# A change to a kernel

A Trainium2 kernel in raw Bass. Each change is traced through the code before it is run; then its result is given, and at the end why.

## The inputs

From the reference program:

~~~python
D_MODEL = 2048
BATCH = 1
SEQ = 512
DEPTH = 1
DEC_BATCH = 8
DEC_SEQ = 4
PAST_LEN = 2048
PAGE_SIZE = 128
HEAD_DIM = 128
A_WIDTH = D_MODEL // 2
B_WIDTH = D_MODEL // 4
C_WIDTH = D_MODEL - A_WIDTH - B_WIDTH
MIX_WIDTH = A_WIDTH + B_WIDTH + C_WIDTH
A_HEADS = A_WIDTH // HEAD_DIM
A_KV_HEADS = A_HEADS // 4
A_GROUP = A_HEADS // A_KV_HEADS
CMP_LEN = 32
CMP_STRIDE = 16
CMP_HIDDEN = 2 * HEAD_DIM
SLC_LEN = 64
SLC_TOP = 16
WINDOW = 512
FORCE_SCORE = 1e6
POOL_WINDOWS = (2, 4, 8, 16)
B_GROUPS = len(POOL_WINDOWS)
B_GROUP_DIM = B_WIDTH // B_GROUPS
POOL_BUF = max(POOL_WINDOWS) - 1
C_HEADS = C_WIDTH // HEAD_DIM
IDX_HEADS = 4
IDX_DIM = 64
IDX_TOPK_MAX = 256
N_BUCKETS = 32
MAX_DISTANCE = 128
BIAS_HEADS = A_HEADS + C_HEADS
Q_BLOCK = 128
EPS = 1e-6
IN_SIZES = (A_WIDTH, 6 * A_KV_HEADS * HEAD_DIM, 3 * A_HEADS, A_WIDTH,
            B_WIDTH, B_WIDTH,
            C_WIDTH, 2 * HEAD_DIM, IDX_HEADS * IDX_DIM, IDX_DIM, IDX_HEADS, C_WIDTH)
~~~

The reference program's inputs, by name, type and shape:

~~~text
x_prompt: float32 [1, 512, 2048]
x_sample: float32 [8, 4, 2048]
cache_a_kv: float32 [1, 160, 128, 4, 2, 128]
cache_c_kv: float32 [1, 160, 128, 2, 128]
cache_c_kidx: float32 [1, 160, 128, 64]
state_a_win: float32 [1, 8, 512, 2, 2, 128]
state_b_pool: float32 [1, 8, 15, 512]
page_table: int32 [8, 16]
c_prompt: float32 [1, 2048]
c_sample: float32 [8, 2048]
rel_bias: float32 [32, 12]
norm_g: float32 [1, 2048]
w_ada: float32 [1, 2048, 6144]
b_ada: float32 [1, 6144]
w_in: float32 [1, 2048, 6236]
w_out: float32 [1, 2048, 2048]
a_qnorm: float32 [1, 128]
a_knorm: float32 [1, 3, 128]
a_cmp_pe: float32 [1, 2, 32, 128]
a_cmp_w1: float32 [1, 2, 4096, 256]
a_cmp_b1: float32 [1, 2, 256]
a_cmp_w2: float32 [1, 2, 256, 128]
a_cmp_b2: float32 [1, 2, 128]
b_pool_w: float32 [1, 4, 128, 128]
b_scale: float32 [1, 512]
c_qnorm: float32 [1, 128]
c_knorm: float32 [1, 128]
~~~

## The kernel

This version passes the check below. Parts that the changes do not touch are left out, as marked.

~~~python
from contextlib import ExitStack
import math
import numpy as np
import concourse.bass as bass
from concourse import mybir
F32 = mybir.dt.float32
F32R = mybir.dt.float32r
I32 = mybir.dt.int32
ACT = mybir.ActivationFunctionType
ALU = mybir.AluOpType
AX = mybir.AxisListType
P = 128
D = 2048
KD = D // P
T = 512
QT = T // P
DB, DT = 8, 4
TS = DB * DT
TT = T + TS
HALF = TT // 2
PAST, PAGE = 2048, 128
NPG = PAST // PAGE
NPOOL = 5 * DB * NPG // 4
HD = 128
AH, KVH, G = 8, 2, 4
CH = 4
IH, ID = 4, 64
WIN = 512
NB_, MAXD = 32, 128
LS = PAST + TS
NCS = (PAST + DT) // 16 - 1
NCP = T // 16 - 1
NSB = 33
# ... lines 34 to 39 stand in the diff
NEG = -1e30
FLOOR = -1e29
MARK = -3e38
FORCE = 1e6
SCALE = HD ** -0.5
XOFF = PAST + DT - 1
# ... lines 46 to 48 left out
SX = 2052
C_AQ, C_AKV, C_GATE, C_ASIL, C_BIN, C_BSIL = 0, 1024, 2560, 2584, 3608, 4120
C_CQ, C_CKV, C_IQ, C_IK, C_IW, C_CSIL = 4632, 5144, 5400, 5656, 5720, 5724
CW = 256
# ... lines 53 to 121 left out
        self.eng, self.sem, self.n = eng, sem, 0
# ... lines 123 to 128 left out
    def link(self, ins):
        self(ins)
        self.wait()
def build(nc, I, O):
# ... lines 133 to 135 left out
    with ExitStack() as ctx:
# ... lines 137 to 141 left out
        def sb(name, rows, words, dt=F32, at=None):
            where = top[0] if at is None else at
            words_r = -(-words // 8) * 8
            t = nc.alloc_sbuf_tensor_at(name, [rows, words], dt, offset=where)
            if at is None:
                top[0] += 4 * words_r
                assert top[0] <= 229344, (name, top[0])
            return t
        def region(start):
            pos = [start]
            def place(name, rows, words, dt=F32):
                t = sb(name, rows, words, dt, at=pos[0])
                pos[0] += 4 * (-(-words // 8) * 8)
                assert pos[0] <= 229344, (name, pos[0])
                return t
            return place, pos
# ... lines 158 to 181 left out
        mask_at = top[0]
# ... lines 183 to 186 left out
        st = sb("st", P, 64)
        b1e = sb("b1e", P, 4)
        mix = sb("mix", P, KD * TT)
        base_free = top[0]
# ... lines 191 to 201 left out
        big0 = dpos[0]
# ... lines 203 to 224 left out
        PIECE = KD // 2 * CW
        pw_at = [(hw_at[2], hw_at[2] + 4 * PIECE), (hw_at[0], hw_at[0] + 4 * PIECE),
                 (base_free, base_free + 4 * PIECE), (base_free + 4 * AH * T, b_at)]
        pw_raw = [sb(f"pw_raw{i}", P, PIECE, at=a) for i, (a, _) in enumerate(pw_at)]
        pw_lo = [sb(f"pw_lo{i}", P, PIECE, F32R, at=a) for i, (a, _) in enumerate(pw_at)]
        pw_hi = [sb(f"pw_hi{i}", P, PIECE, F32R, at=a) for i, (_, a) in enumerate(pw_at)]
        assert PIECE <= CH * T and PIECE <= 4 * (16 + T) and 2 * PIECE <= AH * T
        sq = ext("sq", P, TT)
        spart = sb("spart", P, CW, at=epos[0] - 4 * TT + 4 * 144)
# ... lines 234 to 237 left out
        assert 1400 <= 2 * TS + 2 * TT + T
        pmix = sb("pmix", P, TT, at=big_end + 4 * (2 * TS + 2 * TT + T + 4 * (16 + T) + 4 * DB * 20))
        tmp, tp = region(big0)
        prw = tmp("prw", TS, 1024)
        pq, _ = region(iq_at)
# ... lines 243 to 245 left out
        w2P = sb("w2P", P, 2 * 2 * P, at=ik_at)
        assert 256 + 256 + 192 <= 2 * TT and 512 <= T
        w1c = [sb(f"w1c{i}", P, 4 * 256, at=base_free + 4096 * i) for i in range(4)]
        att, apos = region(tp[0])
        bias = att("bias", P, 12 * T)
# ... lines 251 to 264 stand in the diff
        wrkE = sb("wrkE", P, LS, at=b_at)
        assert LS <= 4 * (16 + T) and NIX * 4 * ID <= AH * T and 4 * 512 <= CH * T and 2 * 512 <= 2 * TT
        first, fpos = region(base_free - 4 * KD * TT)
        QW = 12 * 256
        w1hi, w1lo, w1S = [], [], []
        for i in range(4):
            at = big0 if i == 0 else base_free - 4 * KD * TT + 8 * QW * (i - 1)
            w1hi.append(sb(f"w1hi{i}", P, QW, F32R, at=at))
            w1lo.append(sb(f"w1lo{i}", P, QW, F32R, at=at + 4 * QW))
            w1S.append(sb(f"w1S{i}", P, QW, at=at + 4 * QW))
# ... lines 275 to 278 left out
        wa = [sb(f"wa{i}", P, AQ, at=(big0 + 8 * QW, wa_at)[i]) for i in range(2)]
        mpart = sb("mpart", P, AW, at=big0 + 8 * QW + 4 * AQ)
        assert 8 * QW + 4 * AQ + 4 * AW == 4 * KD * TT
        ohr = sb("ohr", NB_ + 1, XL, at=big0 + 8 * QW)
        btmp = sb("btmp", 12, XL, at=wa_at)
        xq = sb("xq", P, D // 2, at=mask_at)
# ... lines 285 to 290 left out
        assert fpos[0] <= big0
        second, _ = region(big0 + 4 * KD * TT)
        odd = [second(f"xnat{4 + i}", P, 4 * 256) for i in range(4)]
        xnat = [second(f"xnat{i}", P, 4 * 256) for i in range(4)] + odd
        xat = big0 + 4 * KD * TT
# ... lines 296 to 299 left out
        xrow = [sb(f"xrow{i}", P, D, at=xat + 4 * 4096 + 4 * D * i) for i in range(2)]
        w2S = second("w2S", P, 2 * 2 * P)
        kcb.append(second("kcb1", P, 256))
        xh = [second(f"xh{i}", P, 3 * 4 * P, F32R) for i in range(2)]
        xl_at = [xat + 8 * 4096 + 2048 + 1024 + 2 * 6144 + 6144 * i for i in range(2)]
# ... lines 305 to 328 stand in the diff
        wo_lo = [sb(f"wo_lo{i}", P, KD * CW, F32R, at=base_free + 4 * KD * CW * i) for i in range(3)]
        wo_hi = [ou(f"wo_hi{i}", P, KD * CW, F32R) for i in range(2)]
        mix_hi = ou("mix_hi", P, KD * TT, F32R)
        mix_lo = sb("mix_lo", P, KD * TT, F32R, at=base_free - 4 * KD * TT)
        yT = [ou(f"yT{i}", P, TT) for i in range(4)]
        xres = [ou(f"xres{i}", P, 5 * CW) for i in range(2)]
        yrow = [ou(f"yrow{i}", P, 5 * CW) for i in range(2)]
        ident = con[:, K_ID:K_ID + P]
        ones = con[:, K_ONE:K_ONE + P]
        bank = [ctx.enter_context(nc.psum_tensor(f"bank{i}", [P, 512], F32)) for i in range(8)]
# ... lines 339 to 341 left out
        d_smp = nc.dram_tensor("bias_sample", (3, 16, SX), F32).ap()
        d_sel = nc.dram_tensor("selection", (P, LS), F32).ap()
        d_cmp = nc.dram_tensor("compressed", (2, P, DB * KVH * P), F32).ap()
# ... lines 345 to 349 left out
        ph_pe, ph_act, ph_dve, ph_pool = (sem(n) for n in ("ph_pe", "ph_act", "ph_dve", "ph_pool"))
# ... lines 351 to 388 left out
        q_ps = sem("q_ps")
        q_s = sem("q_s")
# ... lines 391 to 395 left out
        q_o = sem("q_o")
# ... lines 397 to 399 left out
        kb_in = [sem(f"kb_in{i}") for i in range(4)]
# ... lines 401 to 404 left out
        kb_mm = sem("kb_mm")
# ... lines 406 to 408 left out
        kv_out, kv_in = [sem(f"kv_out{i}") for i in range(2)], sem("kv_in")
# ... lines 410 to 425 left out
        mx_in, mxc_in, mxb_in = sem("mx_in"), sem("mxc_in"), sem("mxb_in")
        sb_in = sem("sb_in")
        vr_in = [sem(f"vr_in{i}") for i in range(NVR)]
        kk_in = [sem(f"kk_in{i}") for i in range(4)]
        wv_in = sem("wv_in")
        vh_in = [sem(f"vh_in{i}") for i in range(2)]
        pv_b = sem("pv_b")
        pv_c, pv_s = sem("pv_c"), sem("pv_s")
        un_ps = sem("un_ps")
        un_s = sem("un_s")
# ... lines 436 to 494 left out
        for z, (c, _, _) in enumerate(pieces):
# ... lines 496 to 500 left out
        def piece(tiles, z):
            c, _, nk = pieces[z]
# ... lines 503 to 523 left out
        assert max(ix_slot) < J0
        early_rounds = [j for j in range(J0 + 10, njobs) if j < normT[0] or (j in normT and (j - normT[0]) % 3 != 2)]
        assert len(early_rounds) == EARLY_ROUNDS
        units = [("A", i, h) for i in range(QT) for h in range(AH)] + [("C", i, h) for i in range(QT) for h in range(CH)]
        NUA = QT * AH
        sblocks = []
        for u in range(2):
            sblocks += [(u, "win", b, f) for f in range(2) for b in range(4 * u, 4 * u + 4)]
            sblocks += [(u, "slc", b, f) for f in range(8) for b in range(4 * u, 4 * u + 4)]
        sblocks += [(2, "c", b, f) for f in range(4) for e in range(2) for b in range(e, DB, 2)]
        NDMA = {"win": 1, "slc": 2, "c": 4}
        IXB = (0, 2, 4, 6, 1, 3, 5, 7)
        kkneed, kc_ = [], [0] * 4
        for n, (_, kind, _, _) in enumerate(sblocks):
            kc_[n % NKR // 2] += 16 * NDMA[kind]
            kkneed.append(kc_[n % NKR // 2])
# ... lines 540 to 546 stand in the diff
            elif m < 20:
                vneed.append((vh_in[m // 2 % 2], 16 * NPG))
            else:
                vneed.append((kb_in[m - 20], 512 + 16 * NPG))
        NBLK = (40, 40, 32)
        FIRSTB = (0, 40, 80)
        STEPS = (("head", 0), ("body", 0), ("head", 1), ("turn", 0), ("body", 1), ("head", 2), ("turn", 1), ("body", 2), ("turn", 2))
        def blocks_of(step, u):
            f = FIRSTB[u]
            return range(f, f + 8) if step == "head" else range(f + 8, f + NBLK[u])
        def pgroups(u):
            t = [(sS[:, i * P:(i + 1) * P], P) for i in range(16)] + [(sS[:, PAST:LS], TS)]
# ... lines 559 to 562 left out
        for step, u in STEPS:
# ... lines 564 to 570 left out
        for step, u in STEPS:
# ... lines 572 to 579 left out
        def pages_of(eng, regs):
            held = [None]
            def page(b, i):
# ... lines 583 to 590 left out
        def row_page(eng, page, g, x):
            kv, b, t, i = g // DB, g % DB, x // 4, x % 4
            r = page(b, x)
            eng.dma_start(xnat[(4 * g + t) % 8][32 * i:32 * i + 32, :].rearrange("p (l x) -> p l x", l=4),
                          ca[bass.ds(r, 1), :, kv, :, :].rearrange("a (p l) h c -> (a p) l (h c)", l=4)).then_inc(xn_in[g % 2], 16)
        def key_block(eng, regs, n):
            _, kind, b, f = sblocks[n]
            slot, s = kn[n % NKR], kk_in[n % NKR // 2]
# ... lines 599 to 601 left out
            elif kind == "slc":
                for i, r in enumerate(block_pages(eng, regs, b, 2 * f, 2)):
                    eng.dma_start(slot[:, i * 256:(i + 1) * 256], ca[bass.ds(r, 1), :, 2, :, :].rearrange("a p h c -> (a p) (h c)")).then_inc(s, 16)
            else:
                for i, r in enumerate(block_pages(eng, regs, b, 4 * f, 4)):
                    eng.dma_start(slot[:, i * P:(i + 1) * P], cc[bass.ds(r, 1), :, 0, :].rearrange("a p c -> (a p) c")).then_inc(s, 16)
        cki = I["cache_c_kidx"].rearrange("l n p c -> (l n) p c")
        def indexer_keys(eng, page, n):
# ... lines 610 to 612 left out
            for i in range(4):
                r = page(b, 4 * q + i)
                eng.dma_start(ixn[n % NIX][:, i * ID:(i + 1) * ID], cki[bass.ds(r, 1), :, :].rearrange("a p c -> (a p) c")).then_inc(kb_in[n // 4 % 4], 16)
        def values(eng, page, m):
            if NVR <= m < 20:
# ... lines 618 to 625 stand in the diff
                    r = page(m // 2, 8 * (m % 2) + i)
                    eng.dma_start(slot[:, i * 256:(i + 1) * 256], ca[bass.ds(r, 1), :, 3, :, :].rearrange("a p h c -> (a p) (h c)")).then_inc(s, 16)
            else:
                for i in range(NPG):
                    r = page(m - 16, i)
                    eng.dma_start(slot[:, i * P:(i + 1) * P], cc[bass.ds(r, 1), :, 1, :].rearrange("a p c -> (a p) c")).then_inc(s, 16)
        def bc(ap, n):
            return ap.unsqueeze(2).broadcast_to([ap.shape[0], ap.shape[1], n])
        def after(eng, n):
            eng.wait_ge(ph_pe, n)
            eng.wait_ge(ph_act, n)
            eng.wait_ge(ph_dve, n)
            if n == 3:
                eng.wait_ge(ph_pool, 1)
# ... lines 640 to 692 left out
        def take_p(eng, copy, u, gi, gt, src, s):
            if u >= 1:
                eng.wait_ge(pv_b, 8 * u)
# ... lines 696 to 704 left out
        def take_k(eng, copy, n, gt, s):
            eng.wait_ge(kb_tr, gt + 1)
            if n >= NKT:
                eng.wait_ge(kb_mm, 32 + n - NKT + 1)
            copy(kT[n % NKT][:, :], bank[5 + gt % 2][:, :]).then_inc(s, 1)
        def unit_exps(eng, A, u, when):
# ... lines 711 to 714 left out
            else:
                eng.wait_ge(un_s, u + 1)
                A(sS[:, :], sS[:, :], ACT.Exp, bias=us[:, 6:7], accum_out=us[:, 10:11]).then_inc(un_e, 1)
        def early(v, V, u, link, ttr):
            v.wait_ge(un_ps, 2 * u + 1)
# ... lines 720 to 731 left out
        def select(v, V, u, link):
# ... lines 733 to 738 left out
            link(V.tensor_tensor(t, at[1], at[2], ALU.add))
            link(V.tensor_tensor(t, t, at[3], ALU.add))
            link(V.scalar_tensor_tensor(out=t, in0=t, scalar=2.0, in1=at[0], op0=ALU.mult, op1=ALU.add))
            link(V.tensor_tensor(t, t, at[4], ALU.add))
            link(V.tensor_tensor(t, t, con[:, K_FB:K_FB + NSB], ALU.max))
            for _ in range(TOPB // 8):
                link(V.max(us[:, 24:32], t))
                link(V.match_replace(t, us[:, 24:32], t, MARK))
            link(V.tensor_scalar(bmask[:, 0:NSB], t, MARK, NEG, ALU.not_equal, ALU.mult))
            link(V.tensor_scalar(sC[:, 0:NCS], sC[:, 0:NCS], gateS[:, u:u + 1], None, ALU.mult))
            link(V.tensor_scalar(sW[:, :], sW[:, :], us[:, 13:14], gateS[:, 4 + u:5 + u], ALU.mult, ALU.mult))
# ... lines 750 to 756 stand in the diff
                link(V.tensor_tensor(s3, s3, bc(bmask[:, 0:32], 64), ALU.add))
                link(V.tensor_reduce(us[:, 2:3], sS[:, :], AX.X, ALU.max))
            else:
                link(ttr(sS[:, :], sS[:, :], wrk[:, :], us[:, 2:3]))
            V.tensor_scalar(us[:, 6:7], us[:, 2:3], -1.0, None, ALU.mult).then_inc(un_s, 1)
# ... lines 762 to 766 left out
            V.tensor_scalar(sS[:, :], sS[:, :], us[:, 14:15], None, ALU.mult).then_inc(un_p, 1)
        out_split = [("w", 0)] + [("mix", k) for k in range(KD)] + [("w", nb) for nb in range(1, KD)]
        def out_views(kind, n):
# ... lines 770 to 772 left out
            return [v3(x, "p (k n) -> p k n", n=CW)[:, :, cols] for x in (wo[c % 3], wo_hi[c % 2], wo_lo[c % 3])]
# ... lines 774 to 792 left out
        def _(sp):
# ... lines 794 to 799 left out
            page = pages_of(sp, regs)
# ... lines 801 to 882 left out
            for i in range(QT):
                o = T - P * (i + 1)
                sp.dma_start(b3[:, :, o:o + P], bass.AP(d_rep.tensor, d_rep.offset + 127 + o, [[12 * TXL - 1, P], [TXL, 12], [1, P]])).then_inc(at_sem[i], 16)
                if i == 0:
                    sp.dma_start(mix3[:, 0:8, :], dm[:, 0:8, :]).then_inc(mx_in, 16)
# ... lines 888 to 891 left out
            after(sp, 2)
            for kv in range(2):
                sp.wait_ge(kv_out[kv], 16 * 8)
            for kv in range(2):
                sp.dma_start((kc, vc)[kv][:, :], d_cmp[kv]).then_inc(kv_in, 16)
            sp.wait_ge(iqh_in, 32)
# ... lines 898 to 904 stand in the diff
                    if n >= NKR:
                        if n % 4 >= 2:
# ... lines 907 to 926 stand in the diff
                if c >= 3:
                    sp.wait_ge(y_ps, 2 * (c - 2))
                elif c == 0:
                    sp.wait_ge(kb_tr, kb_gt[len(sblocks) - 1] + 1)
                sp.dma_start(v3(wo[c % 3], "p (k n) -> p k n", n=CW), wout[:, :, c * CW:(c + 1) * CW]).then_inc(wo_in[c % 3], 16)
                if c >= 2:
                    sp.wait_ge(y_fin, 4 * (c - 1))
                elif c == 0:
                    after(sp, 4)
                x5, cols = v3(xres[c % 2], "p (i d) -> p i d", i=5), slice(c * CW, (c + 1) * CW)
# ... lines 937 to 939 left out
        def _(pool):
# ... lines 941 to 955 left out
            for t in range(DT):
                pool.dma_start(d_smp.rearrange("u (t g) x -> t u g x", t=DT)[t], bass.AP(d_rows.tensor, d_rows.offset + 3 - t, [[4 * XL, 3], [XL, 4], [1, SX]])).then_inc(b_dma, 16)
# ... lines 958 to 976 left out
            for g in range(16):
# ... lines 978 to 982 left out
                pool.dma_start(d_cmp[kv][:, b * CW:(b + 1) * CW], kcb[g % 2][:, :]).then_inc(kv_out[g % 2], 16)
# ... lines 984 to 997 left out
            page = pages_of(pool, [pool.alloc_register(f"value_page{i}") for i in range(NPG)])
            comp = {"kcmp": 0, "vcmp": 1, "kslc": 2, "vslc": 3}
            for j, (kind, b, t, c) in enumerate(jobs):
# ... lines 1001 to 1022 left out
                if j in staged:
# ... lines 1024 to 1034 left out
                    else:
                        for b in range(DB):
                            out(O["a_win_s"][0, b, WIN - DT:WIN, 0].rearrange("t h c -> t (h c)"), s[DT * b:DT * b + DT, :], si if b == 0 else None)
                else:
                    pool.wait_ge(m_free, j + 1)
                    v = 0 if kind == "vslc" else 1
                    src = vnat3[:, t, v * CW:(v + 1) * CW] if t < QT else vN[:, v * CW:(v + 1) * CW]
# ... lines 1042 to 1045 left out
                    else:
                        for b in range(DB):
                            out(O["a_win_s"][0, b, WIN - DT:WIN, 1].rearrange("t h c -> t (h c)"), vN[DT * b:DT * b + DT, CW:2 * CW])
            pool.wait_ge(pl_c, 2)
            out(O["b_pool_p"][0, 0], prw[1:16, 0:512])
            for b in range(DB):
                out(O["b_pool_s"][0, b, 11:15, :], prw[DT * b:DT * b + DT, 512:1024])
            for i in range(4):
# ... lines 1054 to 1061 stand in the diff
            for c in range(D // CW):
                pool.wait_ge(y_fin, 4 * (c + 1))
                pool.dma_start(oy[:, :, c * CW:(c + 1) * CW], v3(yrow[c % 2], "p (i d) -> p i d", i=5)[:, 0:QT, :]).then_inc(y_out, 16)
                pool.dma_start(oys[:, c * CW:(c + 1) * CW], v3(yrow[c % 2], "p (i d) -> p i d", i=5)[0:TS, QT, :]).then_inc(y_out, 16)
                pool.wait_ge(y_out, 32 * (c + 1))
        @block.tensor
        def _(pe):
# ... lines 1069 to 1137 left out
            def row_turn(x):
                p, h = x // 2, x % 2
                g, l = p // 4, p % 4
                if l == 0 and h == 0:
                    pe.wait_ge(xn_in[g % 2], 16 * NPG * (g // 2 + 1))
# ... lines 1143 to 1228 left out
            def hook(j):
# ... lines 1230 to 1270 left out
                if j in ix_slot:
                    s = ix_slot[j]
                    if s[0] == "dots":
                        _, i, h, n = s
# ... lines 1275 to 1279 left out
            def ix_turn(n):
                if n % 4 == 0:
                    pe.wait_ge(kb_in[n // 4 % 4], 256 * (n // 16 + 1))
# ... lines 1283 to 1287 left out
            def ix_mm(n0):
# ... lines 1289 to 1292 left out
                for n in range(n0, n0 + 4):
                    b = IXB[n % 8]
                    r = 32 * (b // 2)
                    mm(bank[6][r:r + 32, :], zi[:, b * 32:(b + 1) * 32], ixT[n % 4][:, :], start=(n % 8 < 4), stop=(n % 8 >= 4),
                       tile_position=(0, r)).then_inc(kb_mm, 1)
# ... lines 1298 to 1452 left out
            def qk(u):
                grp, i, h = units[u]
                nk = P * (i + 1)
                if u >= 1:
                    pe.wait_ge(q_s, u)
                if grp == "A":
# ... lines 1459 to 1462 left out
                    mm(bank[1][:, 0:nk], q, kwinT[:, k * T:k * T + nk], start=True, stop=True).then_inc(q_ps, 1)
                else:
                    mm(bank[0][:, 0:nk], cqT3[:, h, i * P:(i + 1) * P], ckT[:, 0:nk], start=True, stop=True).then_inc(q_ps, 1)
            def turn_p(u):
# ... lines 1467 to 1470 left out
                if u >= 1:
                    pe.wait_ge(q_ta, u)
                    pe.wait_ge(q_td, min(u, NUA))
# ... lines 1474 to 1481 left out
            def pv(u):
                grp, i, h = units[u]
                pe.wait_ge(q_ta, u + 1)
                pe.wait_ge(q_td, min(u + 1, NUA))
# ... lines 1486 to 1502 left out
                last.then_inc(q_o, 1)
# ... lines 1504 to 1516 left out
            def kb(n):
                nonlocal gt
                u, kind, b, f = sblocks[n]
                pe.wait_ge(kk_in[n % NKR // 2], kkneed[n])
# ... lines 1521 to 1526 left out
            def kmm(n0):
                turn_taken(pe, kb_gt[n0 + 3])
                for k in range(2):
                    for n in range(n0, n0 + 4):
# ... lines 1531 to 1535 left out
                        elif k == 1:
                            r = 32 * (b // 2)
                            last = mm(bank[f][r:r + 32, :], zq[:, 512 + 32 * b:512 + 32 * b + 32], kT[n % NKT][:, :],
                                      start=(b % 2 == 0), stop=(b % 2 == 1), tile_position=(0, r))
                        if k == 1:
                            last.then_inc(kb_mm, 1)
            def pv_tiles(o, cols, products):
                n = len(products)
                for x, (tile, rows, v_, wait, used) in enumerate(products):
# ... lines 1545 to 1547 left out
                    last = mm(o[r:r + 32, :], pT[0:rows, tile * P + cols:tile * P + cols + 32], v_, start=(x < 4), stop=(x >= n - 4), tile_position=(0, r))
                    if used:
                        last.then_inc(pv_b, 1)
            def pv(u, x):
                if x == 0 and u >= 1:
                    pe.wait_ge(un_x, u)
                if u < 2 and x % 2 == 1:
                    b = x // 2
                    pe.wait_ge(pv_c, 4 * u + b + 1)
                    for k in range(KVH):
                        last = mm(bank[7][:, 32 * b + 16 * k:32 * b + 16 * k + 16], opart[:, k * P:(k + 1) * P], con[:, K_SEL + 16 * k:K_SEL + 16 * k + 16], start=True, stop=True)
                    if b == 3:
                        last.then_inc(pv_s, 1)
                elif u < 2:
                    b = x // 2
                    if x == 0:
# ... lines 1564 to 1570 stand in the diff
                    pv_tiles(bank[7][:, P:P + CW], 32 * b, products)
                else:
                    if x >= 2:
                        pe.wait_ge(pv_c, 8 + x - 1)
                    m = 16 + x
                    products = [(16, TS, cvN[:, :], vneed[m], False)]
                    products += [(i, P, (vr[m % NVR] if m < 20 else vx[m - 20])[:, i * P:(i + 1) * P], None, i == NPG - 1) for i in range(NPG)]
                    pv_tiles(bank[x % 2][:, 0:P], 32 * (x // 2), products)
# ... lines 1579 to 1583 left out
            for step, u in STEPS:
                if step == "turn":
                    pe.wait_ge(un_p, u + 1)
                    for src in pgroups(u):
                        kturn(gt)
                        for i, (t, rows) in enumerate(src):
# ... lines 1590 to 1603 left out
                for n in ns:
                    kb(n)
                    y = n - ns[0] + 1
                    if y == 6 and step == "head" and u >= 1:
                        pe.wait_ge(un_s, u)
# ... lines 1609 to 1618 left out
                if u < 2:
# ... lines 1620 to 1622 left out
                    if (step, u) == ("head", 0):
                        pe.wait_ge(kv_in, 48)
# ... lines 1625 to 1633 left out
                    last.then_inc(un_ps, 1)
                elif step == "body":
                    mm(bank[4][:, 0:TS], qf[:, :], ksN[:, 4 * TS:5 * TS], start=True, stop=True).then_inc(un_ps, 1)
# ... lines 1637 to 1648 left out
            for nb in range(KD):
# ... lines 1650 to 1652 left out
                _, wh, wl = out_views("w", nb)
# ... lines 1654 to 1666 left out
        def _(act):
# ... lines 1668 to 1676 left out
            page = pages_of(act, [act.alloc_register(f"row_page{i}") for i in range(NPG)])
# ... lines 1678 to 1687 left out
            def square_half(x):
                w = width(x // 2)
                act.wait_ge(s_x[0], 16 * (x + 1))
                A(xq[0:w, :], xq[0:w, :], ACT.Square, accum_out=st[0:w, x:x + 1]).then_inc(x_std, 1)
            def take_step(m):
# ... lines 1693 to 1702 left out
                else:
                    act.copy(pesum[i][:, :], bank[6][:, 0:CW]).then_inc(item_ev, 1)
# ... lines 1705 to 1709 left out
            def round_rows(p):
                if p >= 2:
                    act.wait_ge(x_used, p - 1)
                for h in range(2):
                    act.wait_ge(xn_tr, 2 * p + h + 1)
                    y, _, _, odd_ = chunks_of(2 * p + h)
# ... lines 1716 to 1757 left out
            for p in range(NPOS + 4):
# ... lines 1759 to 1776 left out
                for at in range(3):
                    if at == 1 and p in SQ_AT:
                        square_half(SQ_AT[p])
                    if at == 1 and p == RSTD_AT:
                        act.wait_ge(x_n, 1)
                        A(st[:, 24:29], st[:, 16:21], ACT.Sqrt, scale=1.0 / D, bias=eps).then_inc(x_std, 1)
# ... lines 1783 to 1793 left out
            def hook(j):
# ... lines 1795 to 1817 left out
                if j in ix_slot and ix_slot[j][0] == "dots":
                    _, i, h, n = ix_slot[j]
# ... lines 1820 to 1823 left out
            def ix_relu(f):
# ... lines 1825 to 1828 left out
                if f < 4:
                    act.wait_ge(kb_mm, 8 * (f + 1))
# ... lines 1831 to 1858 left out
            for j, (kind, b, t, c) in enumerate(jobs):
# ... lines 1860 to 1863 left out
                if 1 <= jj <= 8:
                    for n in range(4 * jj - 4, 4 * jj):
                        act.wait_ge(kb_tr, n + 1)
                        if n >= 4:
                            act.wait_ge(kb_mm, n - 3)
# ... lines 1869 to 1895 left out
                if j in rownorm:
# ... lines 1897 to 1905 left out
                    A(st[0:w, o + 2:o + 2 + nh], st[0:w, o:o + nh], ACT.Sqrt, scale=1.0 / HD, bias=con[0:w, K_EPS:K_EPS + 1]).then_inc(r_std, 1)
# ... lines 1907 to 1937 left out
            def exps(u):
# ... lines 1939 to 1941 left out
                act.wait_ge(q_s, u + 1)
# ... lines 1943 to 1946 left out
            def take_slc(u):
                grp, i, h = units[u]
                act.wait_ge(q_t, u + 1)
                if u >= 2:
                    act.wait_ge(q_o, u - 1)
# ... lines 1952 to 1960 left out
            def partial(u, x):
                if u < 2:
                    act.wait_ge(pv_b, 8 * u + 2 * x + 2)
                    act.copy(opart[:, :], bank[7][:, P:P + CW]).then_inc(pv_c, 1)
                else:
                    act.wait_ge(pv_b, 16 + x + 1)
# ... lines 1967 to 1996 left out
            for kind, n in out_split:
# ... lines 1998 to 2002 left out
                whole, hi, _ = out_views(kind, n)
                act.copy(hi, whole).then_inc(oh_a, 1)
        @block.vector
        def _(v):
# ... lines 2007 to 2027 left out
            def scale_x(t):
                w = width(t)
                v.wait_ge(s_x[t % 2], 16 * (t // 2 + 1) + (160 if t % 2 == 0 else 0))
                V.tensor_scalar(xrow[t % 2][0:w, :], xrow[t % 2][0:w, :], st[0:w, 32 + t:33 + t], None, ALU.mult).then_inc(x_n, 1)
            def sum_taps(kv, i):
                v.wait_ge(w1q_in[i], 16 * (kv + 1 + (i == 1)))
                V.tensor_tensor(w1S[i][:, 2048:3072], w1S[i][:, 0:1024], w1S[i][:, 1024:2048], ALU.add).then_inc(w1s_p, 1)
# ... lines 2035 to 2057 left out
            def modulate():
                v.wait_ge(x_ev, 4 * QT)
                for k in range(0, KD, 2):
                    V.tensor_scalar(hT3[:, k, 0:T], hT3[:, k, 0:T], asc3[:, k, 0:1], mod3[:, k, 0:1], ALU.mult, ALU.add).then_inc(h_ready, 1)
                v.wait_ge(x_ev, 4 * (QT + 1))
                for q in range(4):
                    o = hT3[:, 4 * q:4 * q + 4, T:TT].rearrange("p k (b t) -> p k b t", t=DT)
                    link(V.tensor_tensor(o, o, asc3[:, 4 * q:4 * q + 4, 1:9].unsqueeze(3).broadcast_to([P, 4, DB, DT]), ALU.mult))
                    V.tensor_tensor(o, o, mod3[:, 4 * q:4 * q + 4, 1:9].unsqueeze(3).broadcast_to([P, 4, DB, DT]), ALU.add).then_inc(h_ready, 1)
# ... lines 2067 to 2080 left out
            for p in range(NPOS + 4):
                g = p // 4 - 1
                if g >= 0 and p % 4 == 0:
# ... lines 2084 to 2092 left out
                    V.tensor_tensor(hraw[:, 0:256], mb[:, 0:256], hraw[:, 0:256], ALU.add).then_inc(hr_ok, 1)
# ... lines 2094 to 2107 left out
                if g >= DB and p % 4 == 2:
                    v.wait_ge(kc_ps, g + 1)
                    v.wait_ge(kv_out[g % 2], 16 * (g // 2))
                    V.tensor_tensor(v3(kcb[g % 2], "p (h c) -> p h c", h=2)[0:NCS], bank[4][0:NCS, 0:256].rearrange("p (h c) -> p h c", h=2),
                                    gk[0:NCS, 3 * P:4 * P].unsqueeze(1).broadcast_to([NCS, 2, P]), ALU.add).then_inc(kc_ok, 1)
                for at in range(3):
                    if at == 1 and p in SCALE_AT:
                        scale_x(SCALE_AT[p])
                    if at == 1 and p == RSTD_AT:
                        v.wait_ge(x_std, 2 * (QT + 1))
                        V.tensor_tensor(st[:, 16:21], st[:, 0:10:2], st[:, 1:10:2], ALU.add).then_inc(x_n, 1)
# ... lines 2119 to 2198 left out
            for j, (kind, b, t, c) in enumerate(jobs):
# ... lines 2200 to 2226 left out
                if j in ix_slot:
# ... lines 2228 to 2230 left out
                    if s[0] == "dots":
                        _, i, h, n = s
                        v.wait_ge(ixp_r, n + 1)
                        wi = iwP[:, 4 * i + h:4 * i + h + 1]
                        if h == 0:
                            link(V.tensor_scalar(wk[:, 0:nk], rs[:, 0:nk], wi, None, ALU.mult))
                            V.tensor_tensor(wk[:, P * i:nk], wk[:, P * i:nk], con[:, K_DIAG:K_DIAG + P], ALU.add).then_inc(ixp_a, 1)
                        else:
                            V.scalar_tensor_tensor(out=wk[:, 0:nk], in0=rs[:, 0:nk], scalar=wi, in1=wk[:, 0:nk], op0=ALU.mult, op1=ALU.add).then_inc(ixp_a, 1)
# ... lines 2240 to 2249 left out
                if j in early_rounds:
                    topk(wrkE[:, :], st[:, 48:56], 1)
                    if j == early_rounds[-1]:
                        V.memset(st[:, 56:57], 0.0).then_inc(ix_d, 1)
# ... lines 2254 to 2289 left out
                elif kind in ("kcmp", "vcmp"):
                    V.tensor_copy(s[0:w, :], bk[0:w, 0:CW]).then_inc(m_free, 1)
                elif kind in ("vslc", "vwin"):
                    x = 0 if kind == "vslc" else CW
                    V.tensor_copy(vnat3[:, t, x:x + CW] if t < QT else vN[:, x:x + CW], bk[0:w, 0:CW]).then_inc(m_free, 1)
                else:
# ... lines 2296 to 2317 left out
                    elif kind == "bin":
# ... lines 2319 to 2321 left out
                        V.tensor_copy(bS4[:, b, :, 15:19], b2[:, T - HALF:HALF].rearrange("p (b t) -> p b t", t=DT)).then_inc(m_free, 1)
# ... lines 2323 to 2347 left out
            def scores(u):
# ... lines 2349 to 2354 left out
                v.wait_ge(q_ps, u + 1)
                if u >= 3:
                    v.wait_ge(q_t, u - 2)
                if grp == "A":
# ... lines 2359 to 2362 left out
                    V.tensor_scalar(as_[:, a + 3:a + 6], as_[:, a:a + 3], -1.0, None, ALU.mult).then_inc(q_s, 1)
                else:
# ... lines 2365 to 2369 left out
                    V.tensor_scalar(as_[:, a + 4:a + 5], as_[:, a + 1:a + 2], -1.0, None, ALU.mult).then_inc(q_s, 1)
# ... lines 2371 to 2384 left out
            def take_win(u):
# ... lines 2386 to 2389 left out
                if u >= 2:
                    v.wait_ge(q_o, u - 1)
# ... lines 2392 to 2394 left out
            def gated(u):
                grp, i, h = units[u]
                v.wait_ge(q_o, u + 1)
                if (i, h) == (0, 0):
                    v.wait_ge(mx_in if grp == "A" else mxc_in, 16)
# ... lines 2400 to 2407 left out
                if 0 <= n - 2 < NU:
                    take_win(n - 2)
                if 0 <= n - 3 < NU:
                    gated(n - 3)
            end_phase()
# ... lines 2413 to 2419 stand in the diff
            new_bias(1)
            def outputs(u):
                v.wait_ge(pv_s, u + 1)
                if u < 2:
                    o5 = bank[7][:, 0:P].rearrange("p (b k t g) -> p b k t g", b=4, k=2, t=DT)
                    for h in range(AH):
                        m = mix3[:, h, T + 16 * u:T + 16 * u + 16].rearrange("p (b t) -> p b t", t=DT)
                        last = V.tensor_tensor(m, o5[:, :, h // 4, :, h % 4], m, ALU.mult)
                else:
                    for h in range(CH):
# ... lines 2430 to 2435 stand in the diff
                    for gi, src in enumerate(pgroups(u)):
                        if not by_act[gt]:
                            v.wait_ge(kb_tr, gt + 1)
                            take_p(v, V.tensor_copy, u, gi, gt, src, kb_d)
                        gt += 1
                    if u >= 1:
                        outputs(u - 1)
                    if u == 2:
                        outputs(2)
                    continue
# ... lines 2446 to 2452 stand in the diff
                        mid(v, V, u, link)
# ... lines 2454 to 2467 stand in the diff
                if step == "body":
                    late(v, V, u, link, ttr)
            end_phase()
            after(v, 4)
# ... lines 2472 to 2475 left out
            def y_rows(nb):
# ... lines 2477 to 2484 left out
                V.tensor_tensor(y5[:, 0:QT, j * P:(j + 1) * P], bank[4 + nb % 2][:, :].rearrange("p (i d) -> p i d", i=4), x5[:, 0:QT, j * P:(j + 1) * P], ALU.add).then_inc(y_fin, 1)
                V.tensor_tensor(y5[0:TS, QT, j * P:(j + 1) * P], bank[6 + nb % 2][0:TS, 0:P], x5[0:TS, QT, j * P:(j + 1) * P], ALU.add).then_inc(y_fin, 1)
            for i in range(KD + 2):
                rest(i)
            for nb in range(KD):
# ... lines 2490 to 2498 left out
                V.tensor_tensor(s[:, T:TT].rearrange("p (b t) -> p b t", t=DT), bank[2 * (nb % 2) + 1][:, T - HALF:HALF].rearrange("p (b t) -> p b t", t=DT),
                                bc(mod3[:, 32 + nb, 1:9], DT), ALU.mult).then_inc(y_ev, 1)
# ... lines 2501 to 2528 left out
~~~

## The check

Each version is built for the chip and then run in the instruction-level simulator with its race detector on. The run must end, and the outputs must be finite and agree with the reference within bounds. A version can fail by a data race, a semaphore race, a deadlock, NaN or inf, wrong values, a read of memory that it has not written, or a refusal by the build. The simulator fills memory that was never written with NaN and refuses most reads of bytes that still belong to an earlier tile. The race detector takes semaphore waits and drains, with what follows from them, as order. Queue order serves between TensorE's matmuls and transposes, except in the row-tile case below; on another engine it does not order a compute instruction's write after an earlier compute instruction's read, whatever the distance. It also counts as data races, when nothing orders them, two engines on one PSUM bank and 32-partition quadrant, reads included; two matmuls from different row tiles of one tiling mode into one bank and quadrant; and two Pool instructions in which different Q7 cores both read or both write the same 16 partitions, the cores being counted from each operand's start partition. A wait on an engine's compute instruction covers its earlier compute instructions. Most reads of SBUF or PSUM bytes last written under another tensor's name are refused, padding included.

## Change 1, to the kernel above

~~~diff
--- before.py
+++ after.py
@@ -34,6 +34,8 @@
 TOPB = 16
 NIX = 16
 EARLY_ROUNDS = 10
+FIRST_OPS = 4
+SPREAD = 2 * (32 - EARLY_ROUNDS) - FIRST_OPS
 NKR, NKT, NVR = 8, 8, 4
 XTW = 2 * PAST + 8
 EPS = 1e-6
@@ -251,14 +253,21 @@
         SP_ = [att(f"SP{i}", P, 1056) for i in range(3)]
         PTP = [att(f"PTP{i}", P, 1152) for i in range(2)]
         as_ = att("as_", P, 64)
-        smp, spos = region(base_free)
+        smp, _ = region(base_free)
         kn = [smp(f"kn{i}", P, 512) for i in range(NKR)]
-        s2 = spos[0]
-        keep, _ = region(apos[0] + 12 * 1024)
+        assert NKR * 512 == AH * T
+        cq_at = base_free + 4 * AH * T
+        ks_at = cq_at + 4 * CH * T
+        ck_at = ks_at + 8 * KVH * T
+        vn_at = ck_at + 4 * T
+        cv_at = vn_at + 8 * QT * CW
+        cmp_at = big0 - 8 * KVH * T
+        free_at = apos[0]
+        keep, _ = region(free_at + 12 * 1024)
         kc = keep("kc", P, DB * KVH * P)
         vc = keep("vc", P, DB * KVH * P)
         wrk = keep("wrk", P, LS)
-        sbias = [keep("sbias0", P, SX)]
+        sbias = [keep("sbias0", P, SX)] * 2
         ixn = [sb(f"ixn{i}", P, 4 * ID, at=base_free + 16 * ID * i) for i in range(NIX)]
         ixT = [sb(f"ixT{i}", ID, 512, at=base_free + 4 * AH * T + 4 * 512 * i) for i in range(4)]
         ixr = [sb(f"ixr{i}", P, 512, at=iq_at + 4 * 512 * i) for i in range(2)]
@@ -305,24 +314,30 @@
         xl = [second(f"xl{i}", P, 3 * 4 * P, F32R) for i in range(2)]
         xd = [sb(f"xd{i}", P, 3 * 4 * P, at=xl_at[i]) for i in range(2)]
         pesum = [sb(f"pesum{i}", P, CW, at=mask_at + 4 * CW * i) for i in range(4)]
-        at_, tpos = region(s2)
-        sbias = [sbias[0], sbias[0], at_("sbias1", P, SX)]
-        nbias = at_("nbias", P, 3 * TS)
-        kT_at = tpos[0]
-        kT = [at_(f"kT{i}", P, 512) for i in range(NKT)]
-        vr = [at_(f"vr{i}", P, NPG * P) for i in range(NVR)]
-        wv_at = tpos[0]
-        win_v = at_("win_v", P, 4 * 1024)
-        vx = [sb(f"vx{i}", P, NPG * P, at=(wv_at, kT_at)[i // 2] + i % 2 * 4 * NPG * P) for i in range(4)]
+        bias_at = tp[0]
+        vr = [sb(f"vr{i}", P, NPG * P, at=a) for i, a in enumerate((cmp_at, free_at, bias_at, bias_at + 4 * NPG * P))]
+        win_v = [sb(f"win_v{i}", P, 2 * 1024, at=a) for i, a in enumerate((ks_at, vn_at))]
+        vx = [sb(f"vx{i}", P, NPG * P, at=a) for i, a in enumerate((ks_at, vn_at, free_at + 12 * 1024, free_at + 12 * 1024 + 2 * 4 * DB * KVH * P + 4 * LS))]
+        sbias2 = [sb("sbias2a", P, 1024, at=big0), sb("sbias2b", P, SX - 1024, at=mask_at)]
+        at_, tpos = region(bias_at + 8 * 4 * T)
         sS = at_("sS", P, LS)
+        pT = at_("pT", P, 23 * P)
         sW = at_("sW", P, WIN + TS)
+        kT = [sb(f"kT{i}", P, 512, at=a) for i, a in enumerate((cq_at, cq_at + 2048, cq_at + 4096, cq_at + 6144, ck_at, cv_at))]
+        kT += [at_(f"kT{i}", P, 512) for i in (6, 7)]
+        assert tpos[0] <= free_at
+        at_, tpos = region(free_at + 4 * NPG * P)
         sC = at_("sC", P, P)
-        pT = at_("pT", P, 23 * P)
         imp = at_("imp", P, 5 * 40)
         bmask = at_("bmask", P, 2 * NSB)
         us = at_("us", P, 64)
         opart = at_("opart", P, 2 * P)
-        assert tpos[0] <= apos[0] + 12 * 1024
+        nbias = at_("nbias", P, 3 * TS)
+        assert tpos[0] <= free_at + 12 * 1024
+        def sample_bias(u, a, e):
+            if u < 2:
+                return sbias[0][:, a:e]
+            return sbias2[0][:, a:e] if e <= 1024 else sbias2[1][:, a - 1024:e - 1024]
         ou, _ = region(base_free)
         wo = [ou(f"wo{i}", P, KD * CW) for i in range(3)]
         assert KD * CW <= NKR * 512
@@ -540,7 +555,9 @@
         kkneed = [kkneed[n | 1] for n in range(len(sblocks))]
         vneed, vc_ = [], [0] * NVR
         for m in range(24):
-            if m < 16 or m % 2:
+            if m == 23:
+                vneed.append((kb_in[3], 512 + 16 * NPG))
+            elif m < 16 or m % 2:
                 at = m % NVR if m < 20 else m % NVR - 1
                 vc_[at] += 16 * (8 if m < 16 else 16)
                 vneed.append((vr_in[at], vc_[at]))
@@ -618,8 +635,10 @@
                 eng.wait_ge(pv_b, m - NVR + 1)
             elif 20 <= m < 22:
                 eng.wait_ge(pv_s, 2)
-            elif m >= 22:
-                eng.wait_ge(kb_mm, 32 + len(sblocks))
+            elif m == 22:
+                eng.wait_ge(un_ps, 3)
+            elif m == 23:
+                eng.wait_ge(un_s, 2)
             slot, s = (vr[m % NVR] if m < 20 else vx[m - 20]), vneed[m][0]
             if m < 16:
                 for i in range(8):
@@ -750,7 +769,7 @@
         def late(v, V, u, link, ttr):
             v.wait_ge(un_ps, 2 * u + 2 if u < 2 else 5)
             for f in range(4):
-                V.tensor_tensor(sS[:, 512 * f:512 * f + 512], bank[f][:, :], sbias[u][:, 512 * f:512 * f + 512], ALU.add)
+                V.tensor_tensor(sS[:, 512 * f:512 * f + 512], bank[f][:, :], sample_bias(u, 512 * f, 512 * f + 512), ALU.add)
             link(V.tensor_tensor(sS[:, PAST:LS], bank[4][:, 0:TS], nbias[:, u * TS:(u + 1) * TS], ALU.add))
             if u < 2:
                 s3 = sS[:, 0:PAST].rearrange("p (n s) -> p n s", s=64)
@@ -898,7 +917,6 @@
             sp.dma_start(wrk[:, :], d_sel).then_inc(kv_in, 16)
             for b in range(4):
                 sp.dma_start(sbias[0][32 * b:32 * b + 32, :], d_smp[0:2].rearrange("u r x -> (u r) x")).then_inc(sb_in, 16)
-            after(sp, 3)
             sw = I["state_a_win"][0]
             def keys(step, u):
                 for n in blocks_of(step, u):
@@ -907,20 +925,32 @@
                             continue
                         sp.wait_ge(kb_tr, kb_gt[n - NKR] + 1)
                     key_block(sp, regs, n)
-            for step, u in STEPS:
+            def window_values(b):
+                sp.dma_start(win_v[b // 2 % 2][:, b % 2 * 1024:(b % 2 + 1) * 1024].rearrange("p (i c) -> p i c", c=256),
+                             sw[b, :, 1, :, :].rearrange("(i p) h c -> p i (h c)", p=P)).then_inc(wv_in, 16)
+            sp.wait_ge(q_ps, NUA)
+            keys("head", 0)
+            for b in range(2):
+                window_values(b)
+            sp.wait_ge(ph_pool, 1)
+            sp.wait_ge(q_o, NUA)
+            for b in range(2, 4):
+                window_values(b)
+            after(sp, 3)
+            for step, u in STEPS[1:]:
                 if step == "turn":
                     continue
                 keys(step, u)
-                if (step, u) == ("head", 0):
-                    for b in range(DB):
-                        sp.dma_start(sbias[2][16 * b:16 * b + 16, :], d_smp[2]).then_inc(mx_in, 16)
-                if (step, u) in (("body", 0), ("head", 2)):
-                    if u == 2:
-                        sp.wait_ge(pv_b, 8)
-                    for b in range(2 * u, 2 * u + 4):
-                        sp.dma_start(win_v[:, b % 4 * 1024:(b % 4 + 1) * 1024].rearrange("p (i c) -> p i c", c=256), sw[b, :, 1, :, :].rearrange("(i p) h c -> p i (h c)", p=P)).then_inc(wv_in, 16)
+                if (step, u) == ("body", 0):
+                    for h in range(2):
+                        for b in range(DB):
+                            sp.dma_start(sbias2[h][16 * b:16 * b + 16, :], d_smp[2][:, 0:1024] if h == 0 else d_smp[2][:, 1024:SX]).then_inc(mx_in, 16)
+                if (step, u) == ("head", 2):
+                    sp.wait_ge(pv_b, 8)
+                    for b in range(4, 8):
+                        window_values(b)
             page = pages_of(sp, regs)
-            for m in range(16, 24, 2):
+            for m in (22, 16, 18, 20):
                 values(sp, page, m)
             wout = I["w_out"][0].rearrange("(k p) n -> p k n", p=P)
             for c in range(D // CW):
@@ -1054,8 +1084,14 @@
                 pool.wait_ge(st_out[i], 16 * len(range(i, len(staged), 4)))
             pool.wait_ge(d_out, 16 * outs)
             pool.drain().then_inc(ph_pool, 1)
+            after(pool, 2)
+            for m in range(2):
+                values(pool, page, m)
+            pool.wait_ge(q_s, NUA)
+            for m in range(2, 4):
+                values(pool, page, m)
             after(pool, 3)
-            for m in [*range(16), *range(17, 24, 2)]:
+            for m in (*range(4, 16), 23, 17, 19, 21):
                 values(pool, page, m)
             oy = O["y_prompt"].rearrange("a (i p) d -> p (a i) d", p=P)
             oys = O["y_sample"].rearrange("b t d -> (b t) d")
@@ -1564,7 +1600,7 @@
                         pe.wait_ge(wv_in, 64 * (u + 1))
                     c0 = (4 * u + b) * KVH * P
                     products = [(16, TS, vN[:, 0:CW], None, False), (21, TS, vN[:, CW:2 * CW], None, False), (22, NCS, vc[0:NCS, c0:c0 + CW], None, False)]
-                    products += [(17 + i, P, win_v[:, b * 1024 + i * 256:b * 1024 + (i + 1) * 256], None, False) for i in range(4)]
+                    products += [(17 + i, P, win_v[b // 2][:, b % 2 * 1024 + i * 256:b % 2 * 1024 + (i + 1) * 256], None, False) for i in range(4)]
                     for i in range(NPG):
                         m = 8 * u + 2 * b + i // 8
                         products.append((i, P, vr[m % NVR][:, i % 8 * 256:(i % 8 + 1) * 256], vneed[m] if i % 8 == 0 else None, i % 8 == 7))
@@ -2413,7 +2449,7 @@
             after(v, 3)
             def new_bias(u):
                 link(V.tensor_tensor(nbias[:, u * TS:(u + 1) * TS].rearrange("p (b t) -> p b t", t=DT),
-                                     sbias[u][:, PAST:PAST + DT].unsqueeze(1).broadcast_to([P, DB, DT]),
+                                     sample_bias(u, PAST, PAST + DT).unsqueeze(1).broadcast_to([P, DB, DT]),
                                      con[:, K_BM + u * TS:K_BM + (u + 1) * TS].rearrange("p (b t) -> p b t", t=DT), ALU.add))
             v.wait_ge(sb_in, 16 * 4)
             new_bias(0)
@@ -2430,6 +2466,14 @@
                         m = mix3[:, 12 + h, T:TT]
                         last = V.tensor_tensor(m, bank[7][:, h:P:4], m, ALU.mult)
                 last.then_inc(un_x, 1)
+            def sample_topk(i):
+                if i % 2 == 0:
+                    link(V.max(st[:, 48:56], wrk[:, :]))
+                else:
+                    link(V.match_replace(wrk[:, :], st[:, 48:56], wrk[:, :], MARK))
+            v.wait_ge(kv_in, 48)
+            for i in range(FIRST_OPS):
+                sample_topk(i)
             gt = 32
             for step, u in STEPS:
                 if step == "turn":
@@ -2446,7 +2490,7 @@
                 if step == "body" and u < 2:
                     early(v, V, u, link, ttr)
                 elif step == "body":
-                    v.wait_ge(mx_in, 16 + 16 * DB)
+                    v.wait_ge(mx_in, 16 + 32 * DB)
                     new_bias(2)
                 for x, n in enumerate(blocks_of(step, u)):
                     if step == "body" and u < 2 and x == 5:
@@ -2454,14 +2498,9 @@
                     if step == "body" and u < 2 and x == 22:
                         select(v, V, u, link)
                     if step == "body":
-                        if (u, x) == (0, 0):
-                            v.wait_ge(kv_in, 48)
-                        at, late_ops = 32 * u + x, 2 * (32 - EARLY_ROUNDS)
-                        for i in range(at * late_ops // 88, (at + 1) * late_ops // 88):
-                            if i % 2 == 0:
-                                link(V.max(st[:, 48:56], wrk[:, :]))
-                            else:
-                                link(V.match_replace(wrk[:, :], st[:, 48:56], wrk[:, :], MARK))
+                        at = 32 * u + x
+                        for i in range(at * SPREAD // 88, (at + 1) * SPREAD // 88):
+                            sample_topk(FIRST_OPS + i)
                     gt += 1
                 if (step, u) == ("body", 2):
                     V.tensor_scalar(wrk[:, :], wrk[:, :], MARK, NEG, ALU.not_equal, ALU.mult)
~~~

### Trace

1. The hunks in order.
   - Constants: FIRST_OPS = 4, SPREAD = 2*(32-10)-4 = 40.
   - Layout: named offsets cq_at, ks_at, ck_at, vn_at, cv_at, cmp_at, free_at; `sbias` becomes one tile listed twice.
   - Second layout: vr (except vr[1], at free_at), win_v, vx, sbias2, kT, sS, pT and sW move onto tiles of the prompt attention; sC, imp, bmask, us, opart and nbias go behind vr[1].
   - vneed: m = 23 uses kb_in[3].
   - values(): m = 22 waits un_ps 3, m = 23 waits un_s 2.
   - late and new_bias: `sample_bias`.
   - SP: head 0 keys and windows 0 to 3 come before `after(sp, 3)`; the sbias2 loads follow body 0; order of m is 22, 16, 18, 20.
   - Pool: m = 0..3 come before `after(pool, 3)`, then 4..15, 23, 17, 19, 21.
   - PE: win_v indexed by pair. DVE: mx_in target 16+32*DB, four top-k operations up front.

2. Space. From bias_at+16384: sS 2080, pT 2944, sW 544 and two kT tiles of 512 make 6592 words, 26368 bytes. The printed att tiles left there are bias heads 8 to 11 (2048), SP_ (3168), PTP (2304) and as_ (64), 7584 words, 30336 bytes. `assert tpos[0] <= free_at` holds. Behind vr[1]: 128+200+72+64+256+96 = 816 words, 3264 bytes, in the 4096 that remain of 12 KiB. Both asserts pass.

3. Early key blocks. kn covers base_free for 8*512 = 4096 words, that is AH*T. Could an A unit still be reading its queries? SP runs `sp.wait_ge(q_ps, NUA)`; each unit's last qk matmul carries q_ps, and units list all A before C. NUA = 32 therefore means every A qk has completed. Head 0 is blocks 0..7, all below NKR, so no ring wait is needed and no consumer is required yet.

4. Early windows. win_v[0] is 2048 words at ks_at, the width of two KVH*T key tiles; qk reads `kwinT` there, so q_ps closes it. win_v[1] at vn_at is QT*2*CW = 2048 words. Its readers are the A pv matmuls and Pool's outputs of vnat3. `sp.wait_ge(ph_pool, 1)` and `sp.wait_ge(q_o, NUA)` stand before windows 2 and 3. Pool reaches its drain only after `pool.wait_ge(d_out, 16 * outs)`, so its DMA reads have landed. That the order of tiles matches the named offsets stands in lines left out.

5. Early values. vr[0] at cmp_at and vr[1] at free_at are written after `after(pool, 2)`. free_at is the end of as_, and kc starts 12 KiB later, so vr[1] lies between printed attention tiles. The tenant before big0 is not printed; its last reader cannot be followed. vr[2] and vr[3] cover bias_at through 4096 words, exactly heads 0..7 of bias at 512 words each. Is a head's bias read after the A scores? Pool waits `q_s, NUA`, raised at the end of each unit's scores; C units use the last four heads. The DMA writes into bias were waited for before those scores.

6. Value ring and semaphores. m = 4 waits pv_b 1, m = 15 waits 12, m = 19 waits 16; unchanged. vr_in[0] gets m = 0, 4, 8, 12 (128 each, 512) and then m = 21 (256), matching the loop's order. m = 23 expects kb_in[3] at 512+256 = 768: indexer loads give 8 blocks of 64 = 512, then 16 pages give 256. m = 22 does the same on kb_in[2]. The indexer waits of 256 and 512 belong to phase 2, so the later increments cannot satisfy them early.

7. vx. vx[2] sits on kc, 2048 words each. The printed head step waits kv_in 48 before the compressed scores and ends in a un_ps increment; unit 1's first is un_ps 3, and kc serves only units 0 and 1. vx[3] lies after kc, vc and wrk (2*8192+8320 bytes), hence on sbias0, whose 2052 words hold 2048. late(1) reads sbias0 before its un_s increment, and new_bias(1) ran earlier, so un_s 2 covers both. vx[0] and vx[1] replace win_v; `pv_s` 2 follows unit 1's last products.

8. Can the new order hang? SP issues m = 22 after body 2's keys, and un_ps 3 comes in head 1. Pool reaches m = 23 after m = 15, which needs pv_b 12 from unit 1's pv; un_s 2 precedes turn 1 and so is already there. PE's pv(1) needs wv_in 128, issued after head 2's keys with `pv_b` 8, that is after unit 0's pv. pv(0) needs 64, issued before body 0. No cycle appears.

9. Window reuse. For unit 1, windows 4..7 go to index b//2%2 = 0, 0, 1, 1; the reader uses b//2 of the local b, agreeing. pv_b 8 follows unit 0's last cache product; win_v products come earlier in each list. Column tiles differ between products, but the increment is on a later PE instruction, which a wait treats as covering earlier ones.

10. Sample bias for unit 2. sbias2a is 4096 bytes at big0, the size of prw, whose DMA reads are closed by ph_pool in `after(sp, 3)`. sbias2b is 1028 words at mask_at. The printed xq and pesum there take 1024 words; does the tail spill? Lines 183 to 186 hold the tiles before `st` and are not shown, so the extent is open. If the extent were 1024 words, the four tail words would meet st columns 0 to 3, which no printed phase 4 read uses. Slices f = 0, 1 take sbias2a and f = 2, 3 take sbias2b 0..1024; PAST..PAST+4 gives 1024..1028. No slice straddles the split. The loads number 2*8, giving 256 over the earlier 16, and DVE waits 16+256 = 272.

11. Top-k split. `v.wait_ge(kv_in, 48)` covers kc, vc and wrk. i = 0..3 run max, replace, max, replace. In the bodies, at = 0 gives range(0, 0), at = 44 gives range(20, 20), at = 87 gives range(39, 40); total 40, with 4 before it 44 = 2*22. The offset 4 keeps parity. `link` waits after each operation, so st 48:56 and wrk have no open hazard. SP fills wrk before its phase 3 waits, so this wait cannot block on DVE.

12. kT slots on cq, ck, cv and PTP are written by take_k in the sample phase, after the prompt's readers have finished. Before `after(sp, 4)` the output loads only wo[0], over kn, after the last key block's kb_tr; wo[1] and wo[2] follow `after(sp, 4)`, so moved tiles there are done.

13. Forecast: no printed line leaves a fault. The riskiest new access is Pool's write of vr[2] and vr[3] into bias while C units run, closed by `pool.wait_ge(q_s, NUA)`. What remains is the unprinted tenants at cmp_at and mask_at, where a data race would be the likeliest failure.

Verdict before the run: it passes the check (chance of passing: 73 in 100).

### Result

The version passed the check. It also gave the right result on a Trainium2 chip.

## Why change 1 passed

A near version failed with a semaphore race:

~~~text
SemaphoreRace: PE (I-19120) waits for semaphore $224 vr_in2 >= 512, which can be met by Pool (I-6672) (incremented it to 400), Pool (I-6681) (incremented it to 416), Pool (I-6690) (incremented it to 432), Pool (I-6699) (incremented it to 448), Pool (I-6708) (incremented it to 464), Pool (I-6717) (incremented it to 480), Pool (I-6726) (incremented it to 496), Pool (I-6735) (incremented it to 512) and also by Pool (I-6890) (incremented it to 656), Pool (I-6899) (incremented it to 672), Pool (I-6908) (incremented it to 688), Pool (I-6917) (incremented it to 704), Pool (I-6926) (incremented it to 720), Pool (I-6935) (incremented it to 736), Pool (I-6944) (incremented it to 752), Pool (I-6953) (i [cut]
~~~

From that version to this one:

~~~diff
--- before.py
+++ after.py
@@ -556,5 +556,7 @@
         vneed, vc_ = [], [0] * NVR
         for m in range(24):
-            if m < 16 or m % 2:
+            if m == 23:
+                vneed.append((kb_in[3], 512 + 16 * NPG))
+            elif m < 16 or m % 2:
                 at = m % NVR if m < 20 else m % NVR - 1
                 vc_[at] += 16 * (8 if m < 16 else 16)
~~~

The place where the near version broke is the ring semaphore for m = 23. Pool now issues `(*range(4, 16), 23, 17, 19, 21)`, so 23 directly follows 15. At that point Pool has seen only `pv_b` 12 (from m = 15) and `un_s` 2. Neither orders it after PE's wait for m = 14, whose cache products come later in unit 1, or after the increments of m = 14.

In the near version `m % 2` sent 23 to `vr_in[23 % 4 - 1]`, which is `vr_in[2]`. That semaphore takes m = 2, 6, 10, 14 at 128 each, so PE waits for 512. The message fits: the increments to 400 through 512 are those of m = 14. The listed ones from 656 up, on the way to 768, are those of m = 23.

Here `vneed.append((kb_in[3], 512 + 16 * NPG))` moves 23 to a semaphore whose earlier PE waits are `256 * (n // 16 + 1)`, at most 512, in the indexer, before `after(pool, 3)`. In the printed before-kernel 23 shared `vr_in[2]`, but came last, after 19 had waited for `pv_b` 16 and behind `kb_mm`, so PE's wait for 512 was past.

The rule, that one wait must not be met by two unordered sets of increments, comes from the message. The DMA page agrees about DMAs sharing a semaphore.

The trace in hindsight. The forecast was right. Step 6 decided it: it counts `kb_in[3]` as 512 + 256 = 768 and says the indexer's earlier waits cannot be met early. It does not ask what `vr_in[2]` would have done with 23 moved forward. The summary in step 1 is too wide: it puts all of vx and sbias2 on tiles of the prompt attention, while vx[2] and vx[3] go onto kc and sbias0 and sbias2a onto prw, as steps 7 and 10 say; nothing later rests on it. The recounts agree: 6592 of 7584 words, 3264 of 4096 bytes, 272 on `mx_in`, 40 spread operations. Steps 4, 5, 7 and 10 rest partly on left-out lines: the order of the prompt tiles, the tenant at `cmp_at`, which bias heads C units read, the matmuls that read `kc`, and the extent at `mask_at`. The passing run settles these doubts for the checker, and the chip run gave right values.

To carry over. When a change issues a DMA earlier in a ring, check that its completion semaphore has no earlier consumer wait still open at the new place, unless the DMA is ordered after the increments which that wait counts. Counts that sum correctly do not show that order.
